# A change to a kernel

A Trainium2 kernel in Tile. Each change is traced through the code before it is run; then its result is given, and at the end why.

## The inputs

From the reference program:

~~~python
D_MODEL = 1024
BATCH = 1
SEQ = 512
DEPTH = 1
HEAD_DIM = 64
FOX_HEADS = 8
FOX_WIDTH = FOX_HEADS * HEAD_DIM
DIFF_HEADS = 4
DIFF_QK_WIDTH = DIFF_HEADS * 2 * HEAD_DIM
DIFF_V_DIM = 2 * HEAD_DIM
DIFF_V_WIDTH = DIFF_HEADS * DIFF_V_DIM
IN_WIDTH = 3 * FOX_WIDTH + FOX_HEADS + 2 * DIFF_QK_WIDTH + DIFF_V_WIDTH + 2 * D_MODEL
MEM_LEN = 256
CROSS_HEADS = 4
CROSS_WIDTH = CROSS_HEADS * HEAD_DIM
N_GROUPS = 4
EXPERTS_PER_GROUP = 8
N_EXPERTS = N_GROUPS * EXPERTS_PER_GROUP
TOP_K = 2
D_FF_EXPERT = 512
MOE_BLOCK = 256
Q_BLOCK = 128
ROPE_THETA = 10000.0
NORM_EPS = 1e-6
SUBLN_EPS = 1e-5
FGATE_BIAS_INIT = 3.0
kernel_name = 'hybrid_fox_diffattn_hmoe_block'
~~~

The reference program's inputs, by name, type and shape:

~~~text
x: float32 [1, 512, 1024]
mem: float32 [1, 256, 1024]
positions: int32 [1, 512]
g_mix: float32 [1, 1024]
w_in: float32 [1, 1024, 5128]
b_fgate: float32 [1, 8]
w_branch_a: float32 [1, 512, 1024]
w_branch_b: float32 [1, 512, 1024]
w_out: float32 [1, 1024, 1024]
lambda_q1: float32 [1, 64]
lambda_k1: float32 [1, 64]
lambda_q2: float32 [1, 64]
lambda_k2: float32 [1, 64]
g_diff_sub: float32 [1, 128]
g_cross: float32 [1, 1024]
g_mem: float32 [1, 1024]
w_cq: float32 [1, 1024, 256]
w_ckv: float32 [1, 1024, 512]
w_co: float32 [1, 256, 1024]
g_ffn: float32 [1, 1024]
w_group: float32 [1, 1024, 4]
b_group: float32 [1, 4]
w_expert: float32 [1, 1024, 32]
b_expert: float32 [1, 32]
w_exp_gate: float32 [1, 32, 1024, 512]
w_exp_up: float32 [1, 32, 1024, 512]
w_exp_down: float32 [1, 32, 512, 1024]
g_final: float32 [1024]
~~~

## The kernel

This version passes the check below. Parts that the changes do not touch are left out, as marked.

~~~python
import math
from contextlib import ExitStack
from fractions import Fraction
import concourse.bass as bass
import concourse.tile as tile
from concourse import mybir
from concourse.bass import ds
from concourse._compat import with_exitstack
F32 = mybir.dt.float32
F32R = mybir.dt.float32r
BF = mybir.dt.bfloat16
I32 = mybir.dt.int32
AF = mybir.ActivationFunctionType
OP = mybir.AluOpType
AX = mybir.AxisListType
P = 128
D = 1024
S = 512
NT = S // P
KD = D // P
MEM = 256
NE = 32
CAP = 64
QUAD = 4
NEG = -1.0e30
NPG = 18
NLD = 3
NPG2 = 4
RING = 15
EARLY = {10: "Z", 11: "Y"}
FF = 512
LAM0 = 0.8 - 0.6 * math.exp(-0.0)
@with_exitstack
# ... lines 34 to 40 stand in the diff
    cp = ctx.enter_context(tc.tile_pool(name="cp", bufs=1))
    pgp = ctx.enter_context(tc.tile_pool(name="pgp", bufs=NPG))
    ps = ctx.enter_context(tc.tile_pool(name="ps", bufs=1, space=bass.MemoryType.PSUM))
    ctx.enter_context(tc.manual_schedule())
    wstack, cstack = ExitStack(), ExitStack()
    c2 = cstack.enter_context(tc.tile_pool(name="c2", bufs=1, side="right"))
    c1 = wstack.enter_context(tc.tile_pool(name="c1", bufs=1))
    wk = wstack.enter_context(tc.tile_pool(name="wk", bufs=2))
    def page(shape, dt, name):
        return pgp.tile(list(shape), dt, name=name, tag="pg")
    bufs = {"w": 7, "pt": 5, "xn": 3, "tiny": 32, "ld": NLD}
    def work(shape, dt, name, tag="w"):
        return wk.tile(list(shape), dt, name=name, tag=tag, bufs=bufs[tag])
    def half(shape, dt, name):
        return work(shape, dt, name, "pt")
    def big(name, shape=(P, D), dt=F32, tag="xn"):
# ... lines 57 to 59 left out
    def bank(name, tag):
        return ps.tile([P, 512], F32, name=name, tag=tag, bufs={"a": 2, "s": 4, "y": 2}[tag])
    def bcast(ap, n):
        return bass.AP(tensor=ap.tensor, offset=ap.offset, ap=[[0, P], [1, n]])
    xv = x[0].rearrange("(t p) d -> p t d", p=P)
    X = [page([P, 2, D], F32, f"x{i}") for i in range(2)]
    def xt(t):
        return X[t // 2][:, t % 2]
    def gvec(src, name, tag="xn"):
        t = big(name, tag=tag)
        nc.sync.dma_start(t, bcast(src, D))
        return t
    gm = c1.tile([P, KD], F32, name="gm")
    nc.scalar.dma_start(gm, small_g)
    sma = c1.tile([P, 409], F32, name="sma")
    gcc, bf, invf, gsub = (sma[:, a:b] for a, b in ((8, 16), (16, 24), (24, 56), (376, 377)))
# ... lines 76 to 83 stand in the diff
    A.preload_act_table_set("natural_log_exp_and_others")
    XT = [page([P, 2, KD, P], F32, f"xT{i}") for i in range(2)]
    def xT(t, k0=0, n=KD):
        return XT[t // 2][:, t % 2, k0:k0 + n]
    def xt_load(t, k0=0, n=KD):
        nc.sync.dma_start(xT(t, k0, n), x_t[t].rearrange("p (k s) -> p k s", k=KD)[:, k0:k0 + n])
    xt_load(0, 0, 4)
    class Stream:
        def __init__(self):
# ... lines 93 to 95 left out
            self.scale, self.new, self.land, self.ahead = {}, {}, {}, {}
        def add(self, src, k, n):
            self.spec.append((src, k, n))
            return len(self.spec) - 1
        def load(self, upto):
            while self.loaded < min(upto, 2 * len(self.spec), self.done + self.ahead.get(self.loaded // 2, NLD)):
                i, j = divmod(self.loaded, 2)
                src, k, n = self.spec[i]
                sl = slice(j * k // 2, (j + 1) * k // 2)
                if i in self.land:
                    if j == 0:
                        self.land[i] = page([P, k, n], F32, f"wr{i}")
                    raw = self.land[i][:, sl]
# ... lines 109 to 111 left out
                nc.sync.dma_start(raw, src[:, sl])
                if i in self.scale:
                    V.tensor_tensor(raw, raw, self.scale[i][:, sl, None].to_broadcast([P, k // 2, n]), op=OP.mult)
                self.loaded += 1
        def split(self, upto):
            while self.done < min(upto, 2 * len(self.spec)):
                i, j = divmod(self.done, 2)
                self.load(self.done + 1)
                _, k, n = self.spec[i]
                if j == 0:
                    self.hl[i] = [self.new.get((i, u), page)([P, k, n], F32R, f"w{u}{i}") for u in "hl"]
                hi, lo = self.hl[i]
                sl = slice(j * k // 2, (j + 1) * k // 2)
                n = k // 2 // 2 if self.done < 2 else k // 2
                for k0 in range(0, k // 2, n):
                    d = slice(sl.start + k0, sl.start + k0 + n)
# ... lines 128 to 138 left out
    def split(hi, lo, src):
        A.activation(hi, src, AF.Copy)
        V.tensor_tensor(lo, src, hi.bitcast(F32), op=OP.subtract)
    W = Stream()
    def wcols(col):
        return W.add(w_inp[(col - 8 * (col > 1536)) // 256].rearrange("p (k n) -> p k n", k=KD), KD, 256)
# ... lines 145 to 157 left out
    c_dv[1] = wcols(2824)
    W.load(1)
    xt_load(0, 4, 4)
    W.load(2)
    for t in range(1, NT):
        xt_load(t)
    W.load(3)
    nc.sync.dma_start(sma, small_a)
# ... lines 166 to 172 stand in the diff
    V.tensor_scalar(identf, jp, 0.0, None, op0=OP.is_equal)
    epsd = cp.tile([P, 1], F32, name="epsd")
    G.memset(epsd, 1e-6)
    onesf = c1.tile([P, P], F32, name="onesf")
    G.memset(onesf, 1.0)
    onesb = c2.tile([P, P], BF, name="onesb")
    G.memset(onesb, 1.0)
    rT = c1.tile([P, NT], F32, name="rT")
    RT = c1.tile([P, S], F32, name="RT")
    def rsqrt(ss, n, inv_n, eps, name):
        v = tiny([P, n], name + "_v")
        G.tensor_scalar(v, ss, inv_n, eps, op0=OP.mult, op1=OP.add)
# ... lines 185 to 198 left out
        V.scalar_tensor_tensor(t, yf, v, yf, op0=OP.mult, op1=OP.mult)
        V.tensor_scalar(t, t, -0.5, 1.5, op0=OP.mult, op1=OP.add)
        y2 = tiny([P, 1], f"{name}_z") if y2 is None else y2
        V.tensor_tensor(y2, yf, t, op=OP.mult)
        return y2
    def rms_stat(src, name, pool=False, out=None):
        junk = work([P, D], BF, name + "_j")
        ss = tiny([P, 1], name + "_ss")
        A.activation(junk, src, AF.Square, accum_out=ss)
        ln = tiny([P, 1], name + "_ln")
        A.activation(ln, ss, AF.Ln, scale=1.0 / D, bias=epsd)
        r0 = tiny([P, 1], name + "_r0")
        A.activation(r0, ln, AF.Exp, scale=-0.5)
        v = tiny([P, 1], name + "_v")
        if not pool:
            V.tensor_scalar(v, ss, 1.0 / D, 1e-6, op0=OP.mult, op1=OP.add)
            return newton(r0, v, name, out)
        G.tensor_scalar(v, ss, 1.0 / D, 1e-6, op0=OP.mult, op1=OP.add)
        t, y = tiny([P, 1], name + "_t"), tiny([P, 1], name + "_z")
        G.tensor_tensor(t, r0, v, op=OP.mult)
        G.tensor_tensor(t, t, r0, op=OP.mult)
        G.tensor_scalar(t, t, -0.5, 1.5, op0=OP.mult, op1=OP.add)
        G.tensor_tensor(y, r0, t, op=OP.mult)
        return y
    def t4(dst, src, n=4):
        for j in range(n):
            PE.transpose(dst[:, j * P:(j + 1) * P], src[:, j * P:(j + 1) * P], identf)
    def mm3(o, lh, ll, rh, rl, first, last):
        PE.matmul(o, lh, rh, start=first, stop=False)
        PE.matmul(o, lh, rl, start=False, stop=False)
        PE.matmul(o, ll, rh, start=False, stop=last)
# ... lines 230 to 232 left out
    HH = [page([P, 4, S], F32R, f"hh{q}") for q in range(2)]
    HL = [page([P, 4, S], F32R, f"hl{q}") for q in range(2)]
    def hk(H, k, sl=slice(0, S)):
        return H[k // 4][:, k % 4, sl]
    fv = page([P, NT, 512], F32, "fv")
    def nat_unit(chunk, t, dst, d0, name, nt=1, tag="a"):
        wh, wl = W.use(chunk, t // 2)
        o = bank(f"{name}p{t}", tag)
        for i in range(nt):
            sl = slice((t + i) * P, (t + i + 1) * P)
            gemm(o[:, 256 * i:256 * i + 256], KD, lambda k: hk(HH, k, sl), lambda k: hk(HL, k, sl),
                 lambda k: wh[:, k, :], lambda k: wl[:, k, :])
        def evac():
            for i in range(nt):
                A.activation(dst[:, t + i, d0:d0 + 256], o[:, 256 * i:256 * i + 256], AF.Copy, scale=rT[:, t + i:t + i + 1])
        return evac
    def t_unit(chunk, j, evac, name):
        wh, wl = W.use(chunk, j)
        o = bank(f"{name}p{j}", "a")
        sl = slice(j * P, (j + 1) * P)
        gemm(o, KD, lambda k: wh[:, k, sl], lambda k: wl[:, k, sl], lambda k: hk(HH, k), lambda k: hk(HL, k))
        return lambda: evac(j, o)
    def h_split(t, qs=(0, 1)):
        sl = slice(t * P, (t + 1) * P)
        for q in qs:
            split(HH[q][:, :, sl], HL[q][:, :, sl], xT(t, 4 * q, 4))
    def h_gain(t, k0=0, n=KD):
        v = xT(t, k0, n)
        V.tensor_tensor(v, v, gm[:, k0:k0 + n, None].to_broadcast([P, n, P]), op=OP.mult)
# ... lines 262 to 264 left out
    for i in range(14):
        PE.matmul(warm[:, 0:P], identf, identf, start=True, stop=True)
# ... lines 267 to 275 left out
    for t in range(NT):
        evs.append(nat_unit(c_fv[0], t, fv, 0, "fv0", tag="as"[t // 2]))
# ... lines 278 to 292 left out
    for k in range(KD):
        PE.matmul(pz[0:16, :], lg[:, k, :], hk(HH, k), start=(k == 0), stop=False)
        PE.matmul(pz[0:16, :], lg[:, k, :], hk(HL, k), start=False, stop=(k == KD - 1))
    pR = bank("pR", "y")
    for t in range(NT):
        PE.matmul(pR[:, t * P:(t + 1) * P], rT[:, t:t + 1].to_broadcast([P, P]), identf, start=True, stop=True)
# ... lines 299 to 301 left out
    zT = work([16, S], F32, "zT")
    V.tensor_tensor(zT, pz[0:16, :], RT[0:16], op=OP.mult)
    fqk = {}
    def fox_unit(c, w, j):
        if c not in fqk:
            fqk[c] = [page([P, 2, 2, S], F32R, f"fqk{c}{u}") for u in "hl"]
        h, l = (t[:, w, j] for t in fqk[c])
        sc = 0.125 if w == 0 else 1.0
        def evac(j, o):
            v = work([P, S], F32, f"fn{w}{c}{j}")
            V.tensor_tensor(v, o, RT, op=OP.mult)
            A.activation(h, v, AF.Copy, scale=sc)
# ... lines 314 to 317 left out
    for t in range(NT):
        PE.transpose(pzt[:, t * 16:t * 16 + 16], zT[:, t * P:(t + 1) * P], identf[0:16, 0:16])
# ... lines 320 to 322 left out
    V.tensor_tensor(zt, zv[:, :, 0:8], bf[:, None, :].to_broadcast([P, NT, 8]), op=OP.add)
# ... lines 324 to 330 left out
    A.activation(lna, ea, AF.Ln, bias=1.0)
    logf = work([P, NT, 8], F32, "logf")
    V.scalar_tensor_tensor(logf, zf, 0.0, lna, op0=OP.min, op1=OP.subtract)
    trif = c1.tile([P, P], F32, name="trif")
    V.tensor_scalar(trif, jp, 0.0, None, op0=OP.is_ge)
    identb = c1.tile([P, P], BF, name="identb")
    V.tensor_scalar(identb, jp, 0.0, None, op0=OP.is_equal)
    maskb = c1.tile([P, P], BF, name="maskb")
    V.tensor_scalar(maskb, jp, 0.0, NEG, op0=OP.is_gt, op1=OP.mult)
    ltb = c2.tile([P, P], BF, name="ltb")
    V.tensor_scalar(ltb, jp, 0.0, None, op0=OP.is_ge)
    cT = big("cT", (64, S), F32R)
    jm = c1.tile([64, 8], F32, name="jm")
    G.iota(jm, pattern=[[-1, 8]], base=0, channel_multiplier=1, allow_small_or_imprecise_dtypes=True)
# ... lines 345 to 348 left out
    V.tensor_tensor(sel8, jm, jm2, op=OP.add)
# ... lines 350 to 352 left out
    for u in range(NT):
        PE.matmul(pc[:, 8 * u:32], onesf if u else trif, logf[:, 0:NT - u].rearrange("p t c -> p (t c)"),
# ... lines 355 to 360 left out
    for t in range(NT):
        PE.transpose(pct[0:8, t * P:(t + 1) * P], cq[:, t, :], identf)
    ev()
    A.activation(cT[0:8], pct[0:8, :], AF.Copy)
# ... lines 365 to 373 left out
    def rotary_angles():
        G.tensor_scalar(gcc, gcc, 0.125, None, op0=OP.mult)
        G.tensor_tensor(wr, wr, gfc[:, :, None].to_broadcast([P, KD, 36]), op=OP.mult)
        rot["sc"] = page([P, 16, P], F32, "rt")
# ... lines 378 to 380 left out
        G.tensor_tensor(ang, pf[:, :, None].to_broadcast([P, NT, 32]), invf[:, None, :].to_broadcast([P, NT, 32]),
# ... lines 382 to 391 left out
        G.tensor_tensor(k, k, kh, op=OP.subtract)
# ... lines 393 to 400 left out
    def rotary_tables():
# ... lines 402 to 404 left out
        G.tensor_tensor(z2, hf, hf, op=OP.mult)
# ... lines 406 to 412 left out
        G.tensor_tensor(sp, sp, hf, op=OP.mult)
        cn = horner([(-1.0) ** i / math.factorial(2 * i) for i in range(8)], scratch(10))
        sn = scratch(7)
        G.tensor_tensor(sn, sp, cn, op=OP.mult)
        G.tensor_scalar(sn, sn, 2.0, None, op0=OP.mult)
        cs = scratch(8)
        G.tensor_tensor(cs, sp, sp, op=OP.mult)
        G.tensor_scalar(cs, cs, -2.0, 1.0, op0=OP.mult, op1=OP.add)
        for i, (src, nm) in enumerate(((cs, "c"), (sn, "s"))):
            d4 = rot["sc"][:, 12 * i:12 * i + 4].rearrange("p t (a b) -> p t a b", b=32)
            G.tensor_copy(d4, src[:, :, None, :].to_broadcast([P, NT, 4, 32]))
            rot["d4" + nm] = d4
    def rotary_spread():
        r = big("rot", (P, 2, S))
# ... lines 427 to 433 left out
    def lam_calc():
        V.tensor_scalar(gs8, gsub, 1.0 - LAM0, None, op0=OP.mult)
        es = []
        for i in range(2):
# ... lines 438 to 442 left out
            es.append(e)
        V.scalar_tensor_tensor(lam, es[0], LAM0, es[1], op0=OP.add, op1=OP.subtract)
    YAH = page([P, 4, S], F32R, "yah")
    YAL = page([P, 4, S], F32R, "yal")
    def qk_mm(banks, rows, d, j, q0, n):
        for u, w in ((0, 0), (0, 1), (1, 0)):
            for o, r0 in zip(banks, rows):
                r = slice(r0, r0 + 64)
                PE.matmul(o[:, 0:n], d[u][r, 0, j, q0:q0 + P], d[w][r, 1, j, 0:n], start=(u + w == 0), stop=False)
    class Fox:
# ... lines 453 to 455 left out
        def prep(self):
            st = Fox.state[self.pr] = {"cb": big(f"cb{self.pr}", (P, 2, S))}
            for i in range(2):
                o = bank(f"cbp{self.pr}{i}", "s")
                h = 2 * self.pr + i
                PE.matmul(o, sel8[:, h:h + 1].to_broadcast([64, P]), cT, start=True, stop=True)
                A.activation(st["cb"][:, i, :], o, AF.Copy)
        def scores(self):
# ... lines 464 to 467 left out
            for i in range(2):
                PE.matmul(self.banks[i][:, b * P:n], identb, maskb, start=False, stop=True)
        def soft(self):
            pr, b, n = self.pr, self.b, self.n
            st = Fox.state[pr]
# ... lines 473 to 483 left out
            for i in range(2):
                A.activation(self.p[i][:, 0:n], self.p[i][:, 0:n], AF.Exp, bias=bi[:, i:i + 1],
                             accum_out=self.ls[:, i:i + 1])
        def combine(self):
            ri = tiny([P, 2], f"ri{self.pr}{self.b}")
            V.reciprocal(ri, self.ls)
            for i in range(2):
                p = self.p[i][:, 0:self.n]
                V.tensor_scalar(p, p, ri[:, i:i + 1], None, op0=OP.mult)
# ... lines 493 to 502 left out
        def av(self):
            pr, b = self.pr, self.b
            st = Fox.state[pr]
# ... lines 506 to 518 left out
    def swap_matrix():
        for i in range(4):
            sl = slice(32 * i, 32 * i + 32)
# ... lines 522 to 543 left out
    class Diff:
# ... lines 545 to 555 left out
        def soft(self):
# ... lines 557 to 561 left out
            for i in range(4):
# ... lines 563 to 565 left out
                A.activation(t[:, 0:n], self.banks[i][:, 0:n], AF.Exp, bias=bi[:, i:i + 1], scale=0.125,
                             accum_out=ls[:, i:i + 1])
                p.append(t)
            self.p, self.ls = p, ls
        def combine(self):
            g, b, n = self.g, self.b, self.n
            ri = tiny([P, 4], f"dr{g}{b}")
            V.reciprocal(ri, self.ls)
            rl = tiny([P, 4], f"dm{g}{b}")
            V.tensor_scalar(rl, ri, lam, None, op0=OP.mult)
            for u in range(2):
                p1, p2 = self.p[2 * u], self.p[2 * u + 1]
                V.tensor_scalar(p2[:, 0:n], p2[:, 0:n], rl[:, 2 * u + 1:2 * u + 2], None, op0=OP.mult)
                V.scalar_tensor_tensor(p1[:, 0:n], p1[:, 0:n], ri[:, 2 * u:2 * u + 1], p2[:, 0:n],
                                       op0=OP.mult, op1=OP.subtract)
# ... lines 581 to 609 left out
        def scale(self):
# ... lines 611 to 633 left out
    def mem_stat():
        ss = tiny([P, 2], "nm_ss")
        for t in range(2):
            junk = work([P, D], BF, f"nm{t}_j")
# ... lines 638 to 642 left out
    def mem_trans(t):
# ... lines 644 to 646 left out
        sl = slice(t * P, (t + 1) * P)
# ... lines 648 to 654 left out
    def kv_unit(i, j):
# ... lines 656 to 660 left out
        sl = slice(j * P, (j + 1) * P)
# ... lines 662 to 694 left out
    def branch_unit(br_, c, j):
# ... lines 696 to 698 left out
        sl = slice(j * P, (j + 1) * P)
        gemm(o, 4, lambda k: wh[:, k, sl], lambda k: wl[:, k, sl], lambda k: YH[:, k, :], lambda k: YL[:, k, :])
        def evac():
# ... lines 702 to 710 left out
            for i in range(2):
                sl = slice(i * S // 2, (i + 1) * S // 2)
# ... lines 713 to 758 left out
    W.scale[c_cq] = gcc
# ... lines 760 to 763 left out
    its = [Fox(pr, b) for pr in range(4) for b in range(NT)] + [Diff(g, b) for g in range(2) for b in range(NT)]
# ... lines 765 to 769 left out
    prev = fin = done = rows = None
    W.lazy = True
    Fox(0, 0).prep()
    for n, it in enumerate(its):
# ... lines 774 to 817 left out
        done, prev, fin = prev, it, fin2
# ... lines 819 to 841 left out
    pg2 = ctx.enter_context(tc.tile_pool(name="pg2", reuse_waits="tile", bufs=NPG2))
    gq = ctx.enter_context(tc.tile_pool(name="gq", reuse_waits="tile", bufs=1))
    wk = wstack.enter_context(tc.tile_pool(name="wk2", reuse_waits="tile", bufs=2))
    bufs = {"w": 1, "tiny": 32, "q": 2, "qt": 1, "y": 2, "hT": 2, "R": NT}
# ... lines 846 to 848 left out
    def out_unit(t, c, *more):
# ... lines 850 to 855 left out
        for u in (t, *more):
            if more:
                out_part(o[u], u, wh, wl, KD - 1)
            xs = xt(u)[:, 256 * c:256 * c + 256]
            V.tensor_tensor(xs, o[u], xs, op=OP.add)
    def out_part(o, t, wh, wl, k):
        sl = slice(t % 2 * P, (t % 2 + 1) * P)
# ... lines 863 to 879 left out
        A.activation(q, o, AF.Copy, scale=CX["nc", t])
# ... lines 881 to 894 left out
    def cross_soft(t):
# ... lines 896 to 899 left out
        for i in range(2):
# ... lines 901 to 903 left out
            for m in range(2):
                A.activation(p[i][:, m, :], b[:, m * MEM:(m + 1) * MEM], AF.Exp, bias=mx[:, 2 * i + m:2 * i + m + 1],
                             accum_out=ls[:, 2 * i + m:2 * i + m + 1])
# ... lines 907 to 932 left out
    def cross_out(t):
        wh, wl = W.hl[c_co]
        y = CX["yT", t]
        for c in range(2):
            o = bank(f"co{t}{c}", "a")
            sl = slice(512 * c, 512 * c + 512)
            gemm(o, 2, lambda k: y[:, 0, k], lambda k: y[:, 1, k], lambda k: wh[:, k, sl], lambda k: wl[:, k, sl])
            xs = xt(t)[:, sl]
            V.tensor_tensor(xs, o, xs, op=OP.add)
    L = cp.tile([P, NT, 36], F32, name="L")
    def ffn_split(t):
        if t % 2 == 0:
            for u in "hl":
                CX[u, t // 2] = page([P, 2, D], F32R, f"hn{u}{t // 2}")
        h, l = CX["h", t // 2][:, t % 2], CX["l", t // 2][:, t % 2]
        r = CX["nf", t]
        A.activation(h, xt(t), AF.Copy, scale=r)
        V.scalar_tensor_tensor(l, xt(t), r, h.bitcast(F32), op0=OP.mult, op1=OP.subtract)
# ... lines 951 to 958 left out
    def router(t):
        hT = CX["hT", t]
        o = bank(f"lg{t}", "yyaa"[t])
        for k in range(KD):
            PE.matmul(o[0:36, 0:P], wr[:, k], hT[:, k], start=(k == 0), stop=(k == KD - 1))
# ... lines 964 to 966 left out
    def router_t(t):
        o = bank(f"lgt{t}", "yyaa"[t])
        PE.transpose(o[:, 0:36], CX["lT", t], identf[0:36, 0:36])
        V.scalar_tensor_tensor(L[:, t], o[:, 0:36], CX["nf", t], br, op0=OP.mult, op1=OP.add)
    def iota(shape, pattern, base, mult, name, pool=cp):
        t = pool.tile(shape, F32, name=name)
        G.iota(t, pattern=pattern, base=base, channel_multiplier=mult, allow_small_or_imprecise_dtypes=True)
        return t
    down4 = iota([P, 4], [[-1, 4]], 8, 0, "down4", c2)
    down32 = iota([P, NE], [[-1, NE]], 64, 0, "down32", c2)
    slot_f = iota([P, CAP], [[1, CAP]], 1, 0, "slot_f")
# ... lines 978 to 980 left out
    G.tensor_tensor(slot_p, slot_p, ge64, op=OP.add)
    identr = cp.tile([NE, NE], BF, name="identr")
    G.tensor_copy(identr, identf[0:NE, 0:NE])
    Mb = c2.tile([P, NT, NE], BF, name="Mb")
    Wh = [cp.tile([P, NT, NE], F32, name=f"Wh{i}") for i in range(2)]
    mm_ = cp.tile([P, NT, 3], F32, name="mm_")
    def route(t):
        R = work([P, 4, NE + 4], F32, f"R{t}", "R")
        el, ec, pn, e2 = (R[:, i, 0:NE] for i in range(4))
        g1, gp = R[:, 0, NE:NE + 4], R[:, 1, NE:NE + 4]
        gi, k0, k1 = (R[:, 2, NE + i:NE + i + 1] for i in range(3))
# ... lines 992 to 998 left out
        def top(k, v):
            return lambda: V.tensor_reduce(k, v, axis=AX.X, op=OP.max)
        def compare(out, v, k, op, by=None):
            return lambda: V.tensor_scalar(out, v, k, by, op0=op, **({} if by is None else {"op1": OP.mult}))
        return [
# ... lines 1004 to 1007 left out
            masked(el, L[:, t, 4:36], gp[:, :, None].to_broadcast([P, 4, 8]), m0),
# ... lines 1009 to 1023 left out
    rk = cp.tile([P, NT, NE], F32, name="rk")
    GQ, XG = {}, {}
    def ranks(t):
        if t == 0:
            CX["pr"] = bank("pr", "y")
        for u in range(t + 1):
            PE.matmul(CX["pr"][:, t * NE:(t + 1) * NE], ltb if u == t else onesb, Mb[:, u], start=(t == 0),
                      stop=(u == t), skip_group_check=True)
        V.tensor_tensor(rk[:, t], CX["pr"][:, t * NE:(t + 1) * NE], Mb[:, t], op=OP.mult)
    def onehot(q, t):
        if t == 0:
            GQ[q] = gq.tile([P, NT, QUAD, CAP], F32R, name="G", tag="G")
        V.tensor_tensor(GQ[q][:, t], rk[:, t, QUAD * q:QUAD * q + QUAD, None].to_broadcast([P, QUAD, CAP]),
                        slot_f[:, None, :].to_broadcast([P, QUAD, CAP]), op=OP.is_equal)
    def gather(q, kb, t, o, first):
        for u in "hl":
            PE.matmul(o, CX[u, t // 2][:, t % 2, kb * P:(kb + 1) * P], GQ[q][:, t].rearrange("p e s -> p (e s)"),
# ... lines 1041 to 1047 left out
    class Experts:
# ... lines 1049 to 1051 left out
        def fetch(self, new, e, i):
            if i < 4:
                t, w = new([P, 2, 2, FF], F32, f"gu{i}"), w_gu
            else:
                t, w, i = new([P, 2, 2, FF], F32, f"dn{i}"), w_dn, i - 4
# ... lines 1057 to 1059 left out
        def load(self, new):
            while self.next in EARLY:
                self.next += 1
            if self.next < 6 * NE:
# ... lines 1064 to 1066 left out
        def one(self, n, new):
            p, r = divmod(n, 12)
            a, i = (r // 4, r % 4) if r < 8 else (r % 2, 4 + (r - 8) // 2)
            if n < 6 * NE - 4:
# ... lines 1071 to 1073 left out
            if n < 6 * NE - 1:
                return
            es = (2 * p, 2 * p + 1)
            for j in range(2):
                for i in (4, 5):
                    for k in (slice(0, 1), slice(1, 2)) if (j, i) == (1, 5) else (slice(0, 2),):
                        for e in es:
                            src = w_dn[e, i - 4].rearrange("p (j k f) -> p j k f", j=2, k=2)
# ... lines 1082 to 1095 left out
    for step in """T0 N0 U20 Q0 U21 K0 T1 N1 U30 U22 W Q1 S0 M0 K1 U23 U31 N2 T2 S1 P0 Q2 M1 U32 A0 U33 K2 T3 O0 N3 S2
        M2 Q3 P1 X0 K3 F0 A1 S3 M3 P2 R0 O1 L0 P3 F1 z0.0 A2 X1 z0.1 z0.2 z0.3 z0.4
        z0.5 A3 z0.6 z0.7 z0.8 O2 z0.9 z0.10 z0.11 E E E E R1 z0.12 z0.13 H0 X2 F2 L1 r0 O3 o0 z1.0 z1.1 H1 z1.2 z1.3
# ... lines 1099 to 1104 left out
        elif f == "E":
            EX.load(page)
# ... lines 1107 to 1115 left out
        else:
            {"N": lambda t: x_stat(t, "nc"), "F": ffn_stat, "r": ranks, "o": lambda t: onehot(0, t), "X": x_trans, "T": cross_trans, "Q": cross_q, "K": cross_qt, "S": cross_scores, "P": cross_ptrans,
             "A": cross_av, "O": cross_out, "H": ffn_split, "R": router,
             "L": router_t}[f](t)
    for n in range(len(EX.pool), RING):
        EX.load(page2 if 10 <= n < 10 + NPG2 else page)
    pr = CX["pr"]
    for u in range(NT):
        PE.matmul(pr[:, NT * NE:NT * NE + NE], onesb, Mb[:, u], start=False, stop=(u == NT - 1),
                  skip_group_check=True)
    whl = cp.tile([P, NT, NE, 2], F32R, name="whl")
    cnti = cp.tile([1, NE + 1], I32, name="cnti")
    wstack.close()
    cstack.close()
    mk = ctx.enter_context(tc.tile_pool(name="mk", reuse_waits="tile", bufs=2))
    def mt(shape, name, dt=F32, bufs=2):
        return mk.tile(list(shape), dt, name=name, tag=name, bufs=bufs)
    for n, tag in EARLY.items():
        EX.pool[n] = lambda shape, dt, name, tag=tag: mt(shape, tag, dt, 1)
        EX.one(n, EX.pool[n])
    def weights():
        ge = mt([P, NT, 4], "ge", bufs=1)
        V.tensor_tensor(ge, L[:, :, 0:4], mm_[:, :, 2:3].to_broadcast([P, NT, 4]), op=OP.subtract)
        A.activation(ge, ge, AF.Exp)
        gw = mt([P, NT], "gw", bufs=1)
        V.tensor_reduce(gw, ge, axis=AX.X, op=OP.add)
        ex = mt([P, NT], "ex", bufs=1)
        V.tensor_tensor(ex, mm_[:, :, 1], mm_[:, :, 0], op=OP.subtract)
        A.activation(ex, ex, AF.Exp)
        V.scalar_tensor_tensor(gw, ex, 1.0, gw, op0=OP.add, op1=OP.mult)
        V.reciprocal(gw, gw)
        V.tensor_tensor(ex, gw, ex, op=OP.mult)
        for o, w in zip(Wh, (gw, ex)):
            V.tensor_tensor(o, o, w[:, :, None].to_broadcast([P, NT, NE]), op=OP.mult)
        V.tensor_tensor(Wh[0], Wh[0], Wh[1], op=OP.add)
        split(whl[:, :, :, 0], whl[:, :, :, 1], Wh[0])
        cnt = mt([1, NE + 1], "cnt", F32, 1)
        V.tensor_copy(cnt[:, 0:NE], pr[0:1, NT * NE:NT * NE + NE])
        V.tensor_reduce(cnt[:, NE:NE + 1], pr[0:1, NT * NE:NT * NE + NE], axis=AX.X, op=OP.max)
        V.tensor_copy(cnti, cnt)
    WS = {}
    mA = mt([P, 5, 256], "A", F32, 1)
    def gather_out(q, kb, o):
        if kb == 0:
            XG[q] = XG[q - 1] if q else page([P, KD, QUAD * CAP], F32, "xg")
        A.activation(XG[q][:, kb], o, AF.Copy, scale=gfc[:, kb:kb + 1])
    def gather_all(q, kb):
        o = bank(f"ga{kb}", "s")[:, 0:QUAD * CAP]
# ... lines 1164 to 1166 left out
    def slot_weights(q):
        o = bank("ws", "s")
        for i in range(2):
            for t in range(NT):
                PE.matmul(o[:, 4 * i:4 * i + 4], GQ[q][:, t, 2 * i:2 * i + 2].rearrange("p e s -> p (e s)"),
                          whl[:, t, QUAD * q + 2 * i:QUAD * q + 2 * i + 2].rearrange("p e u -> p (e u)"),
                          start=(i + t == 0), stop=(t == NT - 1), skip_group_check=True)
        w = mt([P, 2], "ws")
        for a in range(2):
            r = slice(CAP * a, CAP * a + CAP)
            V.tensor_reduce(w[r], o[r, 0:8].rearrange("p (i a u) -> p i a u", a=2, u=2)[:, :, a], axis=AX.X, op=OP.add)
        WS[2 * q], WS[2 * q + 1] = w[:, 0:1], w[:, 1:2]
    def gate_up(gu, xg, w, i):
        for j in range(2):
            for f in range(2):
                PE.matmul(gu[64 * f:64 * f + 64, :], xg(2 * i + j), w[:, :, j, 256 * f:256 * f + 256],
                          start=(i + j == 0), stop=(i + j == 4))
    def silu_mul(gu, th, h):
        A.activation(th, gu[:, 0:256], AF.Tanh, scale=0.5)
# ... lines 1186 to 1188 left out
    def hidden_t(h, hT):
        pt = bank("pth", "s")
        t4(pt, h, 2)
        A.activation(hT.rearrange("p a b s -> p (a b s)"), pt[:, 0:256], AF.Copy, scale=0.5)
# ... lines 1193 to 1195 left out
    def down(hT, w, f, y, js=(0, 1)):
        for j in js:
            for a in range(len(hT)):
                PE.matmul(y[j][64 * a:64 * a + 64, :], hT[a][:, f % 2, f // 2], w(a, f)[:, j, f % 2],
                          start=(f == 0), stop=(f == 3))
    def down_out(y, ws, rows, y2=None, js=(0, 1)):
        y2 = y2 or mt([P, 2, 2, FF], "Y", F32R, 1)
        yh, yl = y2[:, 0], y2[:, 1]
        for j in js:
            A.activation(yh[rows, j], y[j][rows], AF.Copy, scale=ws)
            V.scalar_tensor_tensor(yl[rows, j], y[j][rows], ws, yh[rows, j].bitcast(F32), op0=OP.mult, op1=OP.subtract)
        return yh[rows], yl[rows]
    at = xt
    def combine(y, oh, t):
        banks = [bank(f"cb{j}", "s") for j in range(2)]
        for u in range(2):
            for j in range(2):
                PE.matmul(banks[j], oh[:, t * P:(t + 1) * P], y[u][:, j], start=(u == 0), stop=(u == 1))
        for j in range(2):
            sl = slice(512 * j, 512 * j + 512)
            xs = at(t)[:, sl]
            V.tensor_tensor(xs, banks[j], xs, op=OP.add)
    rkT = mA[0:NE, 3].bitcast(BF)
    def slots_t(p):
        o = bank("oh", "s")
        for a in range(2):
            PE.matmul(o[64 * a:64 * a + 64, :], identr[:, 2 * p + a:2 * p + a + 1].to_broadcast([NE, CAP]), rkT,
                      start=True, stop=True)
        oh = mt([P, S], "ohT", F32R, 1)
        V.tensor_scalar(oh, o, slot_p, None, op0=OP.is_equal)
        return oh
    def ranks_t():
        prt = bank("prt", "y")
        for t in range(NT):
            PE.transpose(prt[0:NE, t * P:(t + 1) * P], rk[:, t], identf)
        A.activation(rkT, prt[0:NE, :], AF.Copy)
    def overflow():
        spare = NPG2 - sum(EX.pool[n] is page2 for n in range(6 * NE - 8, 6 * NE))
        mreg = nc.values_load(cnti[0:1, NE:NE + 1], min_val=0, max_val=S)
        with tc.If(mreg > CAP):
            with tc.For_i(0, NE, 1) as e:
                ce = nc.values_load(cnti[0:1, ds(e, 1)], min_val=0, max_val=S)
                with tc.If(ce > CAP):
                    pages = [EX.fetch(page2 if i < spare else page, e, i) for i in range(6)]
                    sa = page([P, 1024], F32, "sa")
                    so = page([P, 1024], F32R, "oho")
                    oh = so[0:CAP, 256:768]
                    sb = mA[:, 2, 0:16]
                    rke, wse = sb[:, 0:NT], sb[0:CAP, 4:5]
# ... lines 1245 to 1251 stand in the diff
                            V.tensor_tensor(g, rke[:, :, None].to_broadcast([P, NT, CAP]),
                                            slot_f[:, None, :].to_broadcast([P, NT, CAP]), op=OP.is_equal)
                            xg = sa[:, 256:768].rearrange("p (k s) -> p k s", k=KD)
                            for kb in range(KD):
                                o = bank("gao", "s")[:, 0:CAP]
                                for t in range(NT):
                                    for u in "hl":
                                        PE.matmul(o, CX[u, t // 2][:, t % 2, kb * P:(kb + 1) * P], g[:, t],
                                                  start=(t == 0 and u == "h"), stop=(t == NT - 1 and u == "l"))
                                V.tensor_scalar(xg[:, kb], o, gfc[:, kb:kb + 1], None, op0=OP.mult)
                            ow = bank("wso", "s")
                            for t in range(NT):
                                PE.matmul(ow[0:CAP, 0:2], g[:, t], wte[:, t], start=(t == 0), stop=(t == NT - 1))
                            V.tensor_reduce(wse, ow[0:CAP, 0:2], axis=AX.X, op=OP.add)
                            po = bank("poh", "s")
                            for t in range(NT):
                                PE.transpose(po[0:CAP, t * P:(t + 1) * P], g[:, t].bitcast(F32), identf)
                            V.tensor_copy(oh, po[0:CAP, :])
# ... lines 1270 to 1276 left out
                            y = down_out(y, wse, slice(0, CAP))
                            for t in range(NT):
                                combine(y, oh, t)
    xb = {}
    def x_bank(t):
        xb[t] = b = bank(f"xb{t}", "assy"[t])
        PE.matmul(b, identf, at(t)[:, 512:], start=True, stop=False)
    def first_rows(i):
        if i == 0:
            gather0(NT - 1, 0)
        if i == 1:
            ranks_t()
        if i < 3:
            gather0(NT - 1, i + 1)
# ... lines 1291 to 1308 stand in the diff
        more = q + 1 < NE // QUAD
        final = not more and qi == 1
        h = []
        for a in range(2):
            e = 2 * p + a
            sl = slice((2 * qi + a) * CAP, (2 * qi + a + 1) * CAP)
            gu = bank(f"gu{e}", "a")
            for i in range(4):
                if e == 0:
# ... lines 1318 to 1323 stand in the diff
                weights()
            h.append(silu_mul(gu, mA[:, 4 * a], mA[:, 4 * a]))
# ... lines 1326 to 1335 stand in the diff
            for t in range(NT):
                onehot(1, t)
        late = more and qi == 1
        for t in range(NT):
            if late:
                for kb in (2 * t, 2 * t + 1):
                    gather_all(q + 1, kb)
            if final and t < 3:
                x_bank(t)
            elif prev is not None and not final:
                combine(*prev, t)
            if t == 1:
                hT.append(hidden_t(h[1], slot4(mA[:, 2])))
# ... lines 1349 to 1351 left out
        y = [bank(f"yd{j}", "y") for j in range(2)]
        if final:
            break
        for f in range(4):
            down(hT, lambda a, f: EX.pages[2 * p + a, 4 + f // 2], f, y)
            if f % 2 == 1:
                EX.used(12 * p + 8 + f // 2 * 2, 12 * p + 9 + f // 2 * 2)
        prev = (down_out(y, WS[p], slice(0, P)), oh)
# ... lines 1360 to 1366 stand in the diff
            down(hT, lambda a, f: EX.pages[2 * p + a, 4 + f // 2], f, y, (j,))
    def rows(o, t, j, first):
        for u in range(2):
            PE.matmul(o, oh[:, t * P:(t + 1) * P], y2[:, u, j], start=first and u == 0, stop=(u == 1))
    def half_sum(t):
        b = bank(f"cl{t}", "sass"[t])
        rows(b, t, 0, True)
        xs = at(t)[:, 0:512]
        V.tensor_tensor(xs, b, xs, op=OP.add)
# ... lines 1376 to 1413 stand in the diff
    down_half(1, (0, 1))
# ... lines 1415 to 1439 stand in the diff
    1.0, 0.7498942017555237, 0.5623413324356079, 0.4216965138912201,
    0.3162277638912201, 0.23713737726211548, 0.17782793939113617, 0.1333521455526352,
    0.10000000149011612, 0.0749894231557846, 0.05623413249850273, 0.04216964915394783,
    0.03162277489900589, 0.023713737726211548, 0.017782794311642647, 0.013335213996469975,
    0.009999999776482582, 0.007498942315578461, 0.005623413249850273, 0.0042169648222625256,
    0.003162277629598975, 0.0023713738191872835, 0.0017782794311642647, 0.0013335214462131262,
# ... lines 1446 to 1452 stand in the diff
    import numpy as _np
    import concourse.bacc as _bacc
    import concourse.tile as _tile
    from concourse import mybir as _mybir
    from concourse.bass_utils import run_bass_kernel_spmd as _run
    nc = _bacc.Bacc("TRN2", target_bir_lowering=False, num_devices=1, dynamic_dma_scratch_size=1024)
    arrays, args = {}, []
    given = {n: _np.asarray(a) for n, a in inputs.items()}
    given["x_t"] = given["x"][0].reshape(NT, P, KD, P).transpose(0, 3, 2, 1).reshape(NT, P, KD * P)
    w = given["w_in"][0]
    w2 = _np.concatenate([w[:, :1536], w[:, 1544:]], axis=1)
    given["w_inp"] = w2.reshape(KD, P, 20, 256).transpose(2, 1, 0, 3).reshape(20, P, KD * 256)
    def cols(v):
        return v.reshape(-1, P).T
    def rows(v):
        return _np.broadcast_to(v.reshape(1, -1), (P, v.size))
    def tiles(v):
        return v.reshape(KD, P, -1).transpose(1, 0, 2).reshape(P, -1)
    pos = cols(given["positions"].reshape(-1).astype(_np.int32)).copy().view(_np.float32)
    small = [_np.zeros((P, 8), _np.float32), cols(given["g_cross"]), rows(given["b_fgate"]),
             rows(_np.array(_INV_FREQ, dtype=_np.float32))]
    small += [rows(given[n]) for n in ("lambda_q1", "lambda_k1", "lambda_q2", "lambda_k2")]
    small += [tiles(w[:, 1536:1544]), cols(given["g_diff_sub"]), pos, _np.zeros((P, 28), _np.float32)]
    given["small_g"] = cols(given["g_mix"])
# ... lines 1477 to 1483 stand in the diff
    given["w_dn"] = down.reshape(NE, 2, 2, P, 2, FF).transpose(0, 1, 3, 4, 2, 5).reshape(NE, 2, P, 4 * FF)
    for name in _INS:
        a = _np.ascontiguousarray(given[name])
        arrays[f"in_{name}_dram"] = a
        args.append(nc.dram_tensor(f"in_{name}_dram", a.shape, _mybir.dt.from_np(a.dtype), kind="ExternalInput").ap())
    for i, (shape, dtype) in enumerate(_OUTS):
        dt = _mybir.dt.from_np(_np.dtype(dtype))
        args.append(nc.dram_tensor(f"out_{i}_dram", shape, dt, kind="ExternalOutput").ap())
# ... lines 1492 to 1496 left out
~~~

## The check

Each version is built for the chip and then run in the instruction-level simulator with its race detector on. The run must end, and the outputs must be finite and agree with the reference within bounds. A version can fail by a data race, a semaphore race, a deadlock, NaN or inf, wrong values, a read of memory that it has not written, or a refusal by the build. The simulator fills memory that was never written with NaN and refuses most reads of bytes that still belong to an earlier tile. Tile gives a tile its slot at its first write; tiles of one tag take their slots in the order in which the code first writes them, while other ready work may be reordered; a deadlock over slots is found when the kernel is built.

## Change 1, to the kernel above

~~~diff
--- before.py
+++ after.py
@@ -34,7 +34,7 @@
 def tile_hybrid_block(
     ctx: ExitStack,
     tc: tile.TileContext,
-    x, mem, w_branch_a, w_branch_b, w_out, g_mem, w_cq, w_ckv, w_co, x_t, w_inp, small_g, small_a, small_b, small_c, w_gu, w_dn, out,
+    x, mem, w_branch_a, w_branch_b, w_out, g_mem, w_cq, w_ckv, w_co, x_t, w_inp, small_g, small_a, small_b, small_c, g_final, w_gu, w_dn, out,
 ):
     nc = tc.nc
     V, A, PE, G = nc.vector, nc.scalar, nc.tensor, nc.gpsimd
@@ -76,8 +76,7 @@
     lamv = sma[:, 56:312].rearrange("p (i c) -> p i c", c=64)
     lg_r = sma[:, 312:376].rearrange("p (k c) -> p k c", c=8)
     pos_i = sma[:, 377:381].bitcast(I32)
-    smc = cp.tile([P, 2 * KD], F32, name="smc")
-    gfc, gfn = smc[:, 0:KD], smc[:, KD:2 * KD]
+    gfc = cp.tile([P, KD], F32, name="gfc")
     smb = c2.tile([P, KD * 36 + 36], F32, name="smb")
     wr = smb[:, 0:KD * 36].rearrange("p (k c) -> p k c", c=36)
     br = smb[:, KD * 36:]
@@ -166,7 +165,7 @@
     for i in range(2):
         nc.sync.dma_start(X[i], xv[:, 2 * i:2 * i + 2])
     nc.sync.dma_start(smb, small_b)
-    nc.sync.dma_start(smc, small_c)
+    nc.sync.dma_start(gfc, small_c)
     jp = c1.tile([P, P], F32, name="jp")
     G.iota(jp, pattern=[[1, P]], base=0, channel_multiplier=-1, allow_small_or_imprecise_dtypes=True)
     identf = cp.tile([P, P], F32, name="identf")
@@ -1245,7 +1244,7 @@
                     V.tensor_copy(rke, rk[:, :, ds(e, 1)].rearrange("p t o -> p (t o)"))
                     wte = so[:, 768:776].rearrange("p (t u) -> p t u", u=2)
                     V.tensor_copy(wte, whl[:, :, ds(e, 1)].rearrange("p t o u -> p t (o u)"))
-                    for c in range(1, S // CAP):
+                    with tc.For_i(1, S // CAP, 1) as c:
                         with tc.If(ce > c * CAP):
                             V.tensor_scalar(rke, rke, -float(CAP), None, op0=OP.add)
                             g = so[:, 0:256].rearrange("p (t s) -> p t s", t=NT)
@@ -1291,18 +1290,6 @@
         for i in [0, 1] if i == 0 else [i + 1] if i < 3 else []:
             for j in range(2):
                 gather_out(0, 2 * i + j, CX["g0"][i][:, 256 * j:256 * j + 256])
-    gfin = []
-    def gain_rows():
-        dg = page([P, KD, P], F32, "dg")
-        ones = mA[:, 4, 0:P]
-        G.memset(ones, 1.0)
-        V.tensor_tensor(dg, identf[:, None, :].to_broadcast([P, KD, P]), gfn[:, :, None].to_broadcast([P, KD, P]),
-                        op=OP.mult)
-        gfin.append(gq.tile([P, D], F32, name="gfin", tag="G"))
-        for j in range(2):
-            o = bank(f"gf{j}", "s")
-            PE.matmul(o, ones, dg[:, 4 * j:4 * j + 4].rearrange("p a b -> p (a b)"), start=True, stop=True)
-            A.activation(gfin[0][:, 512 * j:512 * j + 512], o, AF.Copy)
     prev = None
     for p in range(NE // 2):
         q, qi = divmod(p, 2)
@@ -1318,6 +1305,8 @@
                     first_rows(i)
                 gate_up(gu, lambda k: XG[q][:, k, sl], EX.pages[e, i], i)
                 EX.used(12 * p + 4 * a + i)
+                if 4 * e + i in range(4 * NE - 7, 4 * NE - 3):
+                    combine(*prev, 4 * e + i - (4 * NE - 7))
                 if e == NE - 1 and i == 0:
                     overflow()
             if e == 0:
@@ -1326,10 +1315,9 @@
             if a == 0 and more and qi == 0 and p > 0:
                 for t in range(NT):
                     onehot(q + 1, t)
-            if a == 0 and final:
-                gain_rows()
-                for t in range(NT):
-                    combine(*prev, t)
+            if a == 0 and p == NE // 2 - 2:
+                gfin = gq.tile([P, D], F32, name="gfin", tag="G")
+                nc.sync.dma_start(gfin, bcast(g_final, D))
         hT = [hidden_t(h[0], slot4(mA[:, 1]))]
         if p == 0:
             slot_weights(0)
@@ -1360,7 +1348,7 @@
     A.preload_act_table_set("natural_log_exp_and_others")
     ov = out[0].rearrange("(t p) d -> p t d", p=P)
     junk, junk2 = (page([P, 512], BF, f"junk{i}") for i in range(2))
-    st = mt([P, NT, 8], "st", bufs=1)
+    st = mt([P, 8, NT], "st", bufs=1)
     y2 = mt([P, 2, 2, FF], "Y", F32R, 1)
     def down_half(j, fs=range(4)):
         for f in fs:
@@ -1376,38 +1364,37 @@
     def half_stat(t):
         xs = at(t)[:, 0:512]
         if t < NT // 2:
-            A.activation(junk, xs, AF.Square, accum_out=st[:, t, 0:1])
+            A.activation(junk, xs, AF.Square, accum_out=st[:, 0, t:t + 1])
         else:
-            V.tensor_tensor_reduce(junk2, xs, xs, 1.0, 0.0, OP.mult, OP.add, st[:, t, 0:1])
-        G.tensor_scalar(st[:, t, 2:3], st[:, t, 0:1], 1.0 / D, 1e-6, op0=OP.mult, op1=OP.add)
+            V.tensor_tensor_reduce(junk2, xs, xs, 1.0, 0.0, OP.mult, OP.add, st[:, 0, t:t + 1])
     def half_gain(t):
         xs = at(t)[:, 0:512]
-        G.tensor_tensor(xs, xs, gfin[0][:, 0:512], op=OP.mult)
+        V.tensor_tensor(xs, xs, gfin[:, 0:512], op=OP.mult)
     def last(t):
         if t == NT - 1:
             x_bank(t)
         rows(xb[t], t, 1, False)
-        s1, q, ln, r0 = (st[:, t, i:i + 1] for i in range(1, 5))
-        A.activation(junk, xb[t], AF.Square, accum_out=s1)
-        A.activation(ln, s1, AF.Ln, scale=1.0 / D, bias=q)
+        A.activation(junk, xb[t], AF.Square, accum_out=st[:, 1, t:t + 1])
+    def mean(t):
+        s0, s1, q, v = (st[:, i, t:t + 2] for i in range(4))
+        V.tensor_scalar(q, s0, 1.0 / D, 1e-6, op0=OP.mult, op1=OP.add)
+        V.scalar_tensor_tensor(v, s1, 1.0 / D, q, op0=OP.mult, op1=OP.add)
+    def root(t):
+        v, ln, r0 = (st[:, i, t:t + 2] for i in range(3, 6))
+        A.activation(ln, v, AF.Ln)
         A.activation(r0, ln, AF.Exp, scale=-0.5)
     def factor(t):
-        s1, q, _, r0, v, w, r = (st[:, t, i:i + 1] for i in range(1, 8))
-        E = V if t in (0, NT - 1) else G
-        E.tensor_scalar(v, s1, 1.0 / D, q, op0=OP.mult, op1=OP.add)
-        E.tensor_tensor(w, r0, v, op=OP.mult)
-        E.tensor_tensor(w, w, r0, op=OP.mult)
-        E.tensor_scalar(w, w, -0.5, 1.5, op0=OP.mult, op1=OP.add)
-        E.tensor_tensor(r, r0, w, op=OP.mult)
+        v, _, r0, w, r = (st[:, i, t:t + 2] for i in range(3, 8))
+        V.tensor_tensor(w, r0, v, op=OP.mult)
+        V.tensor_tensor(w, w, r0, op=OP.mult)
+        V.tensor_scalar(w, w, -0.5, 1.5, op0=OP.mult, op1=OP.add)
+        V.tensor_tensor(r, r0, w, op=OP.mult)
     def norm(t):
-        r = st[:, t, 7:8]
+        r = st[:, 7, t:t + 1]
         xo = page([P, D], F32, "xo")
-        if t == 0:
-            V.tensor_scalar(xo[:, 0:512], at(t)[:, 0:512], r, None, op0=OP.mult)
-        else:
-            A.activation(xo[:, 0:512], at(t)[:, 0:512], AF.Copy, scale=r)
-        V.scalar_tensor_tensor(xo[:, 512:], xb[t], r, gfin[0][:, 512:], op0=OP.mult, op1=OP.mult)
-        for sl in (slice(0, 512), slice(512, D)) if t in (0, NT - 1) else (slice(0, D),):
+        A.activation(xo[:, 0:512], at(t)[:, 0:512], AF.Copy, scale=r)
+        V.scalar_tensor_tensor(xo[:, 512:], xb[t], r, gfin[:, 512:], op0=OP.mult, op1=OP.mult)
+        for sl in (slice(0, 512), slice(512, D)):
             nc.sync.dma_start(ov[:, t, sl], xo[:, sl])
     down_half(0)
     down_out(y, WS[p], slice(0, P), y2, (0,))
@@ -1415,25 +1402,28 @@
     for t in range(NT):
         if t == NT // 2:
             down_half(1, (2, 3))
+            half_gain(0)
+            half_gain(1)
             down_out(y, WS[p], slice(0, P), y2, (1,))
         half_sum(t)
         if t < NT // 2:
             half_stat(t)
-            half_gain(t)
     half_stat(2)
     half_stat(3)
+    last(0)
+    last(1)
+    mean(0)
+    last(2)
+    root(0)
     half_gain(2)
-    last(0)
+    last(3)
     factor(0)
+    half_gain(3)
     norm(0)
-    last(1)
-    factor(1)
-    last(2)
+    mean(2)
+    root(2)
+    norm(1)
     factor(2)
-    last(3)
-    half_gain(3)
-    norm(1)
-    factor(3)
     norm(2)
     norm(3)
 _INV_FREQ = (
@@ -1446,7 +1436,7 @@
     0.0010000000474974513, 0.0007498941849917173, 0.000562341301701963, 0.0004216965171508491,
     0.0003162277571391314, 0.00023713737027719617, 0.00017782794020604342, 0.0001333521504420787,
 )
-_INS = ['x', 'mem', 'w_branch_a', 'w_branch_b', 'w_out', 'g_mem', 'w_cq', 'w_ckv', 'w_co', 'x_t', 'w_inp', 'small_g', 'small_a', 'small_b', 'small_c',
+_INS = ['x', 'mem', 'w_branch_a', 'w_branch_b', 'w_out', 'g_mem', 'w_cq', 'w_ckv', 'w_co', 'x_t', 'w_inp', 'small_g', 'small_a', 'small_b', 'small_c', 'g_final',
         'w_gu', 'w_dn']
 _OUTS = [((1, 512, 1024), 'float32')]
 def kernel(**inputs):
@@ -1477,7 +1467,7 @@
     given["small_a"] = _np.concatenate(small, axis=1)
     given["small_b"] = _np.concatenate([tiles(_np.concatenate([given["w_group"][0], given["w_expert"][0]], axis=1)),
                                         rows(given["b_group"]), rows(given["b_expert"])], axis=1)
-    given["small_c"] = _np.concatenate([cols(given["g_ffn"]), cols(given["g_final"])], axis=1)
+    given["small_c"] = cols(given["g_ffn"])
     gate, up, down = (_np.asarray(inputs[n])[0] for n in ("w_exp_gate", "w_exp_up", "w_exp_down"))
     gu = _np.stack([w.reshape(NE, 4, 2, P, FF) for w in (gate, up)], axis=2)
     given["w_gu"] = gu.transpose(0, 1, 4, 2, 3, 5).reshape(NE, 4, P, 4 * FF)
~~~

### Trace

1. The hunks in order.
 - The signature gains `g_final` after `small_c`.
 - `smc` [P,16] becomes `gfc` [P,8]; `gfn` goes.
 - The load of `small_c` now fills `gfc`.
 - In `overflow`, the Python loop over c becomes `tc.For_i(1, S // CAP, 1)`.
 - `gain_rows` goes (page "dg", two "s" banks, a "G" tile).
 - The last pair's `combine` is spread over the gate_up steps.
 - `gfin` is allocated (tag "G") and loaded by DMA at p = 14.
 - `st` goes from [P,NT,8] to [P,8,NT].
 - The tail's mean, root and factor work on pairs of tiles, and its calls come in a new order.
 - The host's `small_c` shrinks and `_INS` gains `g_final`.

2. Names and host. Arguments are passed in the order of `_INS`, and both lists read `small_c, g_final, w_gu, w_dn`. `given` holds every input, and the old code already read `given["g_final"]`. `cols(g_ffn)` is [128, 8], the shape of `gfc`. The printed readers (`gather_out`, `overflow`, `rotary_angles`) use columns 0 to 7 only. `bcast` builds a zero-step partition and 1024 elements from the tensor's offset, so a leading axis of one does no harm. A repeated source is legal for a DMA; the destination names each element once.

3. Does `gfin` take the "G" slot while GQ[7] still has readers? The pool has one buffer. `gfin` is first written at p = 14, a = 0, formerly at p = 15. The line that calls `slot_weights` for q > 0 is not printed. The printed rotation suggests a bound: `if a == 0 and more and qi == 0 and p > 0` allocates GQ[q+1] at p = 2q, a = 0, so each GQ[q] with q > 0 likely has its last read emitted before p = 2q, a = 0. For q = 1 that is p = 2, for q = 4 it is p = 8. For q = 7 it is p = 14, a = 0, exactly where `gfin` is written; there `more` is false (8 < 8), so no onehot competes. The gathers of q = 7 ran at p = 13 under `late`. Sizes agree: 4·4·64·4 = 4096 bytes against 1024·4.

4. Can the DMA on the sync queue block in a cycle? It waits for PE readers of GQ[7], all emitted earlier. Later weight loads queue behind it, but none of those readers needs a later load. `gfin` is first read in the tail, and Tile puts the completion wait there. No printed line touches "G" afterwards, and `overflow` builds its own one-hot in `so`.

5. The moved `combine`. 4·NE − 7 = 121, so the range is 121 to 124. At e = 30: i = 1, 2, 3 give t = 0, 1, 2. At e = 31, i = 0 gives t = 3. All four tiles are summed once, and the `final` branch excludes the `elif`. At that time `prev` is pair 14's result. Are its "Y" and "ohT" single buffers still live? The new Y comes after the break; no `slots_t` call stands in the printed lines up to the t loop, and the next `oh` is made after `combine` in the old position too, which lay in e = 30, before the e = 31 work. The line with that call is left out; every printed place before t = 3 of the combine is free of one.

6. PSUM during that interleave. `gate_up` accumulates in a bank of tag "a", `combine` in two of tag "s". The start flag clears bits only in its own bank, so the open group in `gu30` or `gu31` keeps its partial sum; the Trainium skill's PSUM page says the zero region is one 2 KiB bank. Four combines use eight "s" allocations over four slots, each released by the DVE add, which depends only on earlier PE work. No cycle. `x_bank(t)` for t < 3 comes after all four adds and after `overflow`, as before.

7. The removed `gain_rows`. Its page, its two "s" banks and its `mA[:, 4]` write vanish. Nobody else reads `ones` or `dg`. One page fewer is demanded of the 18, which only eases the pages that `overflow` and the tail take.

8. The new loop in `overflow`. c runs 1 to 7, as in the Python range. Each trip compares `ce > c * CAP`; `ce` is loaded once per e, outside. With ce = 70: c = 1 passes (70 > 64), `rke` loses 64 and the body runs; c = 2 fails (70 > 128), through c = 7. The subtraction lies inside the `If`, so `rke` carries across trips in SBUF as it did unrolled. `rke`, `wte` and the pages are written before the loop and read in it. Could the second trip overwrite `g` in `so` or the banks while the first still reads? The back edge is a drain and an all-engine barrier, so the first trip's reads are over. The body's banks and its Y are obtained inside it. Registers grow by one loop counter, with seven copies of the body removed; a comparison of two runtime values is the one new form, and no printed line contradicts it.

9. `st`. `half_stat(t)` writes row 0, `last(t)` row 1. `mean(0)` reads rows 0 and 1, columns 0:2, and writes rows 2 (mean of the first half plus 1e-6) and 3. Its inputs come from half_stat(0), half_stat(1), last(0), last(1), all emitted before. `root(0)` reads row 3, writes 4 and 5. `factor(0)` unpacks rows 3 to 7 and writes 6 and 7. `norm(t)` reads row 7, column t. For columns 2:4, `mean(2)` follows last(2), last(3) and both half_stats; root(2), factor(2), norm(2), norm(3) follow. Rows 2 to 7 are never read before written. `Ln` now has no bias; eps is already in v, so r = v^(-1/2) and one Newton step matches the old.

10. Order of gain and statistic. The square must see x before the gain. half_gain(0) and half_gain(1) stand at t = 2, after half_stat(0) and (1) of the first two trips. half_gain(2) and (3) follow half_stat(2) and (3). Each precedes its norm: half_gain(3) before norm(0). Both `gfin` halves are applied, the second in `scalar_tensor_tensor` with one PSUM input, legal for VectorE.

11. Does `last(0)`, `last(1)` still have banks? xb0 holds an "a", xb1 and xb2 hold two "s"; cl0, cl2 and cl3 rotate in the other two, cl1 in the other "a". xb3 takes a "y" after `down_out` of half 0. xb0 is held until norm(0), and no later allocation in the tail needs its slot.

12. Weighing. No fault found. The riskiest access is the write of `gfin` over GQ[7] at p = 14, likely closed by `if a == 0 and more and qi == 0 and p > 0`, which suggests the same lifetime for GQ[1] to GQ[6]. A residual risk is the runtime loop's comparison and registers at build. The forecast is that the version passes.

Verdict before the run: it passes the check (chance of passing: 83 in 100).

### Result

The version passed the check. It also gave the right result on a Trainium2 chip.

## Why change 1 passed

A near version deadlocked:

~~~text
DeadlockException: Deadlock detected!
Tile Y_8149 (needed by I-7954, BassTileConditionalBlock from kernel.py::1234) is waiting for a slot of tag 'Y' (without tag= or offset=, a tile's tag is its name) of pool 'mk' (bufs=1); all of that tag's slots are held by Y_7902.
If the tiles on a line above must be live at the same time, raise bufs= for their tag or give some of them another tag.
  line 1482, in kernel: with _tile.TileContext(nc) as tc:
~~~

From that version to this one:

~~~diff
--- before.py
+++ after.py
@@ -1306,6 +1306,6 @@
                 gate_up(gu, lambda k: XG[q][:, k, sl], EX.pages[e, i], i)
                 EX.used(12 * p + 4 * a + i)
-                if e == NE - 1:
-                    combine(*prev, i)
+                if 4 * e + i in range(4 * NE - 7, 4 * NE - 3):
+                    combine(*prev, 4 * e + i - (4 * NE - 7))
                 if e == NE - 1 and i == 0:
                     overflow()
~~~

The easiest place to break is tag "Y", one buffer: `y2 = y2 or mt([P, 2, 2, FF], "Y", F32R, 1)`. `prev` holds pair 14's Y until its fourth `combine`, and `overflow()` takes a Y of its own in `y = down_out(y, wse, slice(0, CAP))`. Every `combine` must therefore be written before `overflow()`.

The line that ensures it is `if 4 * e + i in range(4 * NE - 7, 4 * NE - 3):`. The range is 121 to 124: e = 30 with i = 1, 2, 3 gives t = 0, 1, 2, and e = 31 with i = 0 gives t = 3, just above `if e == NE - 1 and i == 0:`.

The near version's `if e == NE - 1:` ran `combine(*prev, 0)`, then `overflow()`, then t = 1 to 3. The conditional block needed a Y slot whose holder still had three later readers. The message says so: a `BassTileConditionalBlock` waits for tag 'Y' of pool 'mk' (bufs=1), held by Y_7902. Likely that is pair 14's Y and the block is the `tc.If` in `overflow`. The message supplies the slot rule; the code supplies the order. In the kernel before the change, all four combines came at the end of e = 30.

The trace in hindsight. The forecast was right, but the trace did not close the real risk. Step 5 asked whether Y was still live, the deciding question. It answered with a false line: "The new Y comes after the break". `overflow()` also writes a Y, through `down_out(y, wse, slice(0, CAP))`, at e = 31, i = 0, before the break. What saves it is that t = 3 is written above that call, an order step 5's own counts give but never compare with `overflow()`.

Step 12 accordingly names `gfin` over GQ[7], not Y, as the riskiest access.

The recounts hold: 121 to 124, eight "s" allocations over four slots, 4096 bytes. Step 3 inferred GQ's last read from rotation because the `slot_weights` call is left out; the pass settles that, and step 8's doubt over the loop's comparison at build.

To carry over. When uses of a tile in a one-buffer tag are moved or spread over a loop, list every call in between that allocates the same tag, conditional blocks included, and check that the last read is written before it.
